# A change to a kernel

A Trainium2 kernel in raw Bass. Each change is traced through the code before it is run; then its result is given, and at the end why.

## The inputs

From the reference program:

~~~python
D_MODEL = 2048
BATCH = 1
SEQ = 256
DEPTH = 1
NSA_HEADS = 16
NSA_KV_GROUPS = 4
NSA_HEAD_DIM = 128
CMP_BLOCK = 32
CMP_STRIDE = 16
SEL_BLOCK = 64
SEL_TOPK = 16
WINDOW = 512
Q_BLOCK = 128
ROPE_THETA = 10000.0
FORCED_SCORE = 1.0e4
SSM_EXPAND = 2
SSM_D_INNER = SSM_EXPAND * D_MODEL
SSM_HEAD_DIM = 64
SSM_HEADS = SSM_D_INNER // SSM_HEAD_DIM
SSM_GROUPS = 8
SSM_STATE = 128
CONV_WIDTH = 4
SSD_CHUNK = 128
XBC_W = SSM_D_INNER + 2 * SSM_GROUPS * SSM_STATE
D_FF = 4 * D_MODEL
EPS = 1e-6
NEG_INF = -1e30
TINY = 1e-30
Q_W = NSA_HEADS * NSA_HEAD_DIM
KV_W = NSA_KV_GROUPS * NSA_HEAD_DIM
NSA_GATE_W = 3 * NSA_HEADS
IN_SIZES = (Q_W, KV_W, KV_W, KV_W, KV_W, KV_W, KV_W, NSA_GATE_W,
            SSM_D_INNER, XBC_W, SSM_HEADS, 2 * D_MODEL)
IN_W = sum(IN_SIZES)
kernel_name = "nsa_mamba2_gated_hybrid_block"
~~~

The reference program's inputs, by name, type and shape:

~~~text
x: float32 [1, 256, 2048]
positions: int32 [1, 256]
norm_mix_w: float32 [1, 2048]
w_in: float32 [1, 2048, 19568]
cmp_pos_k: float32 [1, 32, 128]
cmp_pos_v: float32 [1, 32, 128]
cmp_k_w1: float32 [1, 4096, 128]
cmp_k_w2: float32 [1, 128, 128]
cmp_v_w1: float32 [1, 4096, 128]
cmp_v_w2: float32 [1, 128, 128]
conv_w: float32 [1, 4, 6144]
conv_b: float32 [1, 6144]
dt_bias: float32 [1, 64]
a_log: float32 [1, 64]
ssm_d: float32 [1, 64]
ssm_norm_w: float32 [1, 4096]
w_proj_nsa: float32 [1, 2048, 2048]
w_proj_ssm: float32 [1, 4096, 2048]
w_out: float32 [1, 2048, 2048]
norm_mlp_w: float32 [1, 2048]
w_up: float32 [1, 2048, 8192]
w_down: float32 [1, 8192, 2048]
norm_final_w: float32 [2048]
~~~

## The kernel

This version passes the check below. Parts that the changes do not touch are left out, as marked.

~~~python
from contextlib import ExitStack
import numpy as np
import concourse.bass as bass
from concourse import mybir
F32 = mybir.dt.float32
F32R = mybir.dt.float32r
BF16 = mybir.dt.bfloat16
I32 = mybir.dt.int32
ALU = mybir.AluOpType
ACT = mybir.ActivationFunctionType
AX = mybir.AxisListType
ds = bass.ds
P = 128
S = 256
D = 2048
HD = 128
NH = 16
NG = 4
CMP, STR = 32, 16
NCMP = (S - CMP) // STR + 1
# ... lines 21 to 30 left out
KT = 16
# ... lines 32 to 40 left out
CN1, CSN, CN2, CCB, CCW, CPK, CPV = 0, 16, 48, 64, 112, 304, 336
C_KC, C_VC, C_KS, C_VS, C_KW, C_VW, C_AT = 0, 1, 2, 3, 4, 5, 6
# ... lines 43 to 47 left out
C_PB2 = C_L2 + 6
C_WO = C_PB2 + 4
C_MLP = C_WO + 4
C_END = C_MLP + 32
C_END = C_MLP + 32
E_U, E_KC, E_VC, E_KS, E_KW, E_AT = 0, 4, 5, 6, 7, 8
# ... lines 54 to 60 left out
E_PB2 = E_L2 + 6
E_WO = E_PB2 + 4
E_MLP = E_WO + 4
# ... lines 64 to 69 left out
def build(nc, a, out):
    ctx = ExitStack()
    with ctx:
        def sb(name, shape, dt=F32, c=ctx):
            return c.enter_context(nc.sbuf_tensor(name, shape, dt))
        def sem(name):
            return ctx.enter_context(nc.semaphore(name))
# ... lines 77 to 79 left out
        X7 = ctx.enter_context(nc.psum_tensor("x7", [P, NC], F32))
# ... lines 81 to 83 left out
        LAh = sb("LAh", [P, KT, S], F32R)
        LAl = sb("LAl", [P, KT, S], F32R)
        LBh = sb("LBh", [P, KT, S], F32R)
        LBl = sb("LBl", [P, KT, S], F32R)
# ... lines 88 to 91 left out
        XR = sb("XR", [P, 2, NC])
        Y = sb("Y", [P, 2, NC])
        COLS = sb("COLS", [P, 368])
        identf = sb("identf", [P, P])
# ... lines 96 to 106 left out
        RSX = sb("RSX", [P, 4])
        RS = sb("RS", [P, 4])
# ... lines 109 to 137 left out
        s_pow = sem("rsqrt_ready")
# ... lines 139 to 143 left out
        s_dts = sem("dt_steps_dve")
        s_dta = sem("dt_steps_act")
# ... lines 146 to 151 stand in the diff
        s_kcr = sem("compressed_key_rotated")
        s_vcd = sem("compressed_values_copied")
# ... lines 154 to 183 left out
        s_e3 = sem("y_transposed")
        s_e3a = sem("y_read_by_act")
# ... lines 186 to 192 stand in the diff
        s_fr = sem("final_rsqrt_ready")
        s_fin = [[sem(f"output_ready{t}{n}") for n in range(2)] for t in range(2)]
# ... lines 195 to 197 left out
        def load_group(sp, C, j, w, k0, c0):
# ... lines 199 to 201 left out
            sp.dma_start(raw[:, sl, :, :], w[:, ds(k0 + 2 * j, 2), ds(c0, NC)]).then_inc(s_raw[sl], 16)
        def load_chunk(sp, C, w, k0, c0):
            for j in range(8):
                load_group(sp, C, j, w, k0, c0)
        def split_hi(act, C, j):
# ... lines 207 to 210 left out
            act.activation(hi[:, sl, :, :], raw[:, sl, :, :], ACT.Copy).then_inc(s_hi, 1)
        def split_lo(dve, C, j):
            sl = j % RING
            dve.wait_ge(s_hi, 8 * C + j + 1)
            dve.tensor_tensor(lo[:, sl, :, :], raw[:, sl, :, :], hi[:, sl, :, :].bitcast(F32),
                              ALU.subtract).then_inc(s_lo, 1)
        def slots(eng, split, C, n, hooks, last=False):
            for s in range(n):
                g = s + LEAD
                if not (last and g >= n):
                    split(eng, C + g // 8, g % 8)
                for h in hooks.get(s, ()):
                    h()
        def mm_chunk(pe, C, par, Lh, Ll, hooks, s0=0, need=None, n=NC):
            if not (isinstance(C, int) and C < 2):
                pe.wait_ge(s_acc, C - 1)
            for j in range(8):
                for (se, v) in (need or {}).get(j, ()):
                    pe.wait_ge(se, v)
                mm_group(pe, 8 * C + j, par, j, Lh, Ll, n)
                for h in hooks.get(s0 + j, ()):
                    h()
        def mm_group(pe, g, par, j, Lh, Ll, n=NC):
# ... lines 234 to 273 left out
        def act_split_t(act, e, Lh, k0, wc=None, banks=None, sm=None, done=None):
            for b in range(2):
                act.wait_ge(sm or s_tr, 2 * e + b + 1)
                for c in range(2):
                    ct = 2 * b + c
# ... lines 279 to 282 left out
                    x = act.activation(o, src, ACT.Copy, scale=wc[:, ct:ct + 1] if wc is not None else 1.0)
                x.then_inc(done or s_tra, 1)
        def dve_split_t(dve, e, Lh, Ll, k0, wc=None, banks=None, sa=None, done=None):
            for b in range(2):
                dve.wait_ge(sa or s_tra, 2 * e + b + 1)
                for c in range(2):
                    ct = 2 * b + c
                    dyn = not isinstance(k0, int)
                    o = Ll[:, ds(k0 + ct, 1), :] if dyn else Ll[:, k0 + ct, :]
                    h = Lh[:, ds(k0 + ct, 1), :] if dyn else Lh[:, k0 + ct, :]
# ... lines 293 to 295 left out
                    if wc is None:
                        x = dve.tensor_tensor(o, src, h.bitcast(F32), ALU.subtract)
                    else:
                        x = dve.scalar_tensor_tensor(o, src, wc[:, ct:ct + 1], h.bitcast(F32), ALU.mult, ALU.subtract)
            x.then_inc(done or s_trd, 1)
        def turn_blocks(dve, n, src):
            for t in range(2):
                x = dve.transpose(TBS[n % 2].rearrange("p (b c t j) -> p t c b j", b=4, c=4, t=2)[:, t, :, :, :],
                                  src[:, t, :].rearrange("p (c i b) -> p c b i", c=4, b=4))
            x.then_inc(s_tb, 1)
        def spread_blocks(eng, n, read):
# ... lines 307 to 334 stand in the diff
        XC = XCT[:, 0:4, :]
        TH = XCT[:, 4:8, :]
        XP = XCT[:, :, :].rearrange("p a s -> p (a s)")[:, 0:CMP * NG * NCMP].rearrange(
            "p (i g j) -> p i g j", i=CMP, g=NG)
# ... lines 339 to 348 left out
        KV = view(NG * S, "p (g s) -> p g s", g=NG)
        HT = view(NG * NCMP)
        HS = view(NG * NCMP)
        KCN = view(2 * HD, "p (n d) -> p n d", n=2)[0:NG * NCMP, :, :]
        W2 = view(2 * HD, "p (n d) -> p n d", n=2)
# ... lines 354 to 365 left out
        VCB = GA[0:NCMP, 0, D - NC:D].rearrange("p (g d) -> p g d", g=NG)
        flat_y = Y[:, :, :].rearrange("p t n -> p (t n)")
        PTS = flat_y.rearrange("p (n q) -> p n q", n=2)
        pre = ExitStack()
        TAB = sb("TAB", [P, 2, 3, P], c=pre)
# ... lines 371 to 376 stand in the diff
        maskq = sb("maskq", [P, P], BF16, c=pre)
        GR = sb("GR", [P, NH, 6], c=pre)
# ... lines 379 to 381 left out
        SCB = sb("SCB", [P, 2, NCMP], c=pre)
        EC = sb("EC", [P, 2, NCMP], c=pre)
        PC = sb("PC", [P, 2, P], c=pre)
        CM1 = sb("CM1", [P, 2, NCMP], c=pre)
        CNEG = sb("CNEG", [P, 2, NCMP], c=pre)
# ... lines 387 to 389 left out
        def key_cols(b, g):
            return KG[:, g:g + 2, :, b * P:(b + 1) * P]
        post = ExitStack()
        XTOK = sb("XTOK", [P, 2, NC], c=post)
# ... lines 394 to 396 left out
        NAs = sb("NAs", [P, 2, 8], c=post)
        W = sb("W", [P, 8, 2, P], c=post)
# ... lines 399 to 404 stand in the diff
        CBB = flat_th[:, 0:3 * P].rearrange("p (n l) -> p n l", n=3)
        ST = flat_th[:, NC:2 * NC]
        XD = XTOK
        MG = (Y, XR)
        PT = XC.rearrange("p a s -> p (a s)").rearrange("p (t n) -> p t n", t=2)
# ... lines 410 to 416 stand in the diff
        def heads8(x):
            return x.rearrange("p (h d) -> p h d", h=8)
# ... lines 419 to 428 left out
        def _(sp):
            def load_x(n):
# ... lines 431 to 438 stand in the diff
            load_group(sp, C_KC, 4, w_in, 0, KC0)
            load_x(3)
# ... lines 441 to 447 left out
            for C, c0 in ((C_VC, VC0), (C_KS, KS0), (C_VS, VS0), (C_KW, KW0), (C_VW, VW0)):
                load_chunk(sp, C, w_in, 0, c0)
            with sp.Fori(0, NG) as i:
# ... lines 451 to 466 left out
            for s, (c, j) in enumerate(PAIR):
                sp.wait_ge(s_lo, 8 * C_PB2 + s - RING + 1)
                sp.dma_start(raw[:, s % RING, :, :],
                             w_ss[:, KT + 2 * j:KT + 2 * j + 2, NC * c:NC * (c + 1)]).then_inc(s_raw[s % RING], 16)
            for n in range(2, 4):
                load_chunk(sp, C_PB2 + n, w_ss, KT, NC * n)
            for n in range(4):
                load_chunk(sp, C_WO + n, w_ou, 0, NC * n)
            with sp.Fori(0, 4) as i:
                for k in range(4):
                    load_chunk(sp, C_MLP + 8 * i + k, w_up, 0, D * i + NC * k)
                for k in range(4):
                    load_chunk(sp, C_MLP + 8 * i + 4 + k, w_dn, KT * i, NC * k)
# ... lines 480 to 484 left out
        def _(pool):
            def rms(n, width, o):
# ... lines 487 to 489 left out
                pool.tensor_scalar(VV[:, 0:2], VV[:, 0:2], EPS, None, ALU.add)
                pool.drain()
                pool.tensor_tensor(o, VV[:, 0:2], mhalf[:, 0:2], ALU.pow)
# ... lines 493 to 498 stand in the diff
            pool.memset(PC[:, :, :], 0.0)
            pool.memset(inv[:, 0:2], 1.0 / D)
            pool.memset(inv[:, 2:4], 1.0 / NC)
# ... lines 502 to 512 stand in the diff
            small = [
                (NAT[0:32, 0, :], a["ssm_norm_w"].rearrange("(k p) -> k p", p=P)),
# ... lines 515 to 525 left out
            ] + [(POSI[NCMP * g:NCMP * (g + 1), 2:3],
                  a["positions"][0][STR:S].rearrange("(j i) -> j i", i=STR)[:, STR - 1:STR]) for g in range(NG)]
# ... lines 528 to 541 left out
            pool.wait_ge(s_hid, 1)
# ... lines 543 to 546 left out
            def stage_conv(m, tile):
# ... lines 548 to 550 left out
                pool.tensor_copy(CWs[:, 4, :], COLS[:, ds(tile + CCB, 4)]).then_inc(s_cw, 1)
# ... lines 552 to 554 left out
            with pool.Fori(0, NG) as i:
# ... lines 556 to 559 left out
                for kt in range(2):
                    for b in range(2):
                        pool.tensor_copy(VSs[:, kt, b, :], V_(kt, b)[:, ds(HD * i, HD)]).then_inc(s_stage, 1)
                pool.tensor_copy(VCs[0:NCMP, :].unsqueeze(1), VCB[:, ds(i, 1), :]).then_inc(s_stage, 1)
                stage_conv(i, 32 + 4 * i)
            def stage_scan(g):
                pool.wait_ge(s_e3d, g + 1)
                pool.tensor_copy(NWs[:, :], COLS[:, ds(4 * g + CSN, 4)]).then_inc(s_pg, 1)
# ... lines 568 to 573 left out
            def skip_term(g, e):
                pool.wait_ge(s_trd, e + 1)
                for t in range(2):
                    pool.tensor_tensor(heads8(XD[:, t, :]), heads8(XTOK[:, t, :]),
# ... lines 578 to 582 left out
            def scan_iteration(t, m, e):
                stage_conv(m, 4 * t)
                load_rows(t)
                if not (isinstance(t, int) and t == 0):
                    rms(2 + 2 * t, NC, RS[:, 0:2])
# ... lines 588 to 593 left out
                scan_iteration(5 + i, 9 + i, E_L2 + 2 * i)
            rms(18, NC, RS[:, 0:2])
            pool.wait_ge(s_ey, 8)
# ... lines 597 to 610 stand in the diff
        @block.tensor
        def _(pe):
            pe.wait_ge(s_const, 1)
            pe.wait_ge(s_nw, 16)
            pe.transpose(X6[:, 0:16], NAT[0:16, 4, :], identf[0:16, 0:16]).then_inc(s_colp, 1)
# ... lines 616 to 618 left out
            def small(q):
                pe.wait_ge(s_sml, 2)
                o = X7[0:SMALL, 0:S]
                for k in range(4 * q, 4 * q + 4):
                    wh, wl = LBh[:, k, 0:SMALL], LBl[:, k, 0:SMALL]
                    pe.matmul(o, wh, LAh[:, k, :], start=(k == 0), stop=False)
                    pe.matmul(o, wh, LAl[:, k, :], start=False, stop=False)
                    x = pe.matmul(o, wl, LAh[:, k, :], start=False, stop=(k == KT - 1))
                if q == 3:
                    x.then_inc(s_smm, 1)
            def turn_columns():
                pe.wait_ge(s_small, 16 * N_SMALL)
                pe.wait_ge(s_colc, 1)
                for n, (r, c) in enumerate(((96, 16), (96, 112), (96, 208), (64, 304))):
                    x = pe.transpose(X6[:, c:c + r], NAT[0:r, n, :], identf[0:r, 0:r])
                x.then_inc(s_colp, 1)
            def turn_small():
                pe.wait_ge(s_smt, 1)
                pe.wait_ge(s_vcd, 1)
                for t in range(2):
                    x = pe.transpose(X6[:, SMALL * t:SMALL * (t + 1)], SMT[:, t * P:(t + 1) * P],
                                     identf[0:SMALL, 0:SMALL])
# ... lines 641 to 645 left out
                pe.matmul(X6[:, 0:P], tri[:, :], da, start=True, stop=True)
                pe.matmul(X6[:, P:2 * P], ones[:, :], da, start=True, stop=True).then_inc(s_acs, 1)
            def compress(n):
# ... lines 649 to 658 stand in the diff
                pe.wait_ge(s_colc, 2)
                pe.matmul(X6[0:NG * NCMP, 0:HD], HS[:, :], W2[:, 0, :], start=True, stop=True).then_inc(s_hid, 1)
            def compress_k3():
                pe.wait_ge(s_kcr, 1)
                n = NG * NCMP
                pe.transpose(X6[:, P:P + n], KCN[:, 0, :], identf[0:n, 0:n]).then_inc(s_hid, 1)
            def compress_v2():
                pe.wait_ge(s_hs, 2)
                pe.wait_ge(s_kcr, 2)
                for g in range(NG):
# ... lines 669 to 684 stand in the diff
            mm_chunk(pe, C_KW, 0, LAh, LAl, {0: [turn_small], 6: [cumsum]})
            def turn_cumsums():
                pe.wait_ge(s_dts, 3)
                for t in range(2):
                    x = pe.transpose(X6[0:SH, S + t * P:S + (t + 1) * P], ACS[:, t, :], identf[:, :])
                x.then_inc(s_att, 1)
            mm_chunk(pe, C_VW, 1, LAh, LAl, {0: [turn_cumsums], 2: [lambda: pe_turn(pe, E_KW, Y, [(s_rope, 2)])]})
            pe.wait_ge(s_atc, 1)
            def scores(i, r, e):
# ... lines 694 to 706 left out
                pe.matmul(X7[:, S + NCMP:S + 2 * NCMP], q1, KG[:, i, 0, 2 * P:2 * P + NCMP], start=True, stop=False,
# ... lines 708 to 712 left out
            def turn_probs(i, r, e):
                pe_event(pe, e, [(s_p, 4 * i + r + 1)])
                for b in range(2):
# ... lines 716 to 718 left out
                    pe.transpose(TR[b][:, 384:512], PC[:, b, :], identf[:, :]).then_inc(s_tr, 1)
# ... lines 720 to 753 left out
            def scan_state(g):
                pe.wait_ge(s_cbc, g + 1)
                pe.wait_ge(s_xd, g + 1)
                pe.matmul(X7[:, :], CBB[:, 2, :], XDS[:, :], start=True, stop=True).then_inc(s_st, 1)
# ... lines 758 to 797 left out
            pe.wait_ge(s_acc, C_PB2 - 1)
            for s, (c, j) in enumerate(PAIR):
                if s == 6:
                    pe.wait_ge(s_acc, C_PB2)
# ... lines 802 to 830 left out
        def _(act):
            def take(C, par, o, n=NC, func=ACT.Copy, scale=RSX[:, 0:1]):
                act.wait_ge(s_mm, 8 * C + 8)
                act.activation(o, acc[par][0][:, 0:n], func, scale=scale).then_inc(s_xa, 1)
            def copy_t(e, o):
                act.wait_ge(s_tr, 2 * e + 1)
                act.activation(o, TR[0][:, :].rearrange("p (a s) -> p a s", a=2) if len(o.shape) == 3 else
                               TR[0][:, :].rearrange("p (a k n) -> p a k n", a=2, k=2), ACT.Copy).then_inc(s_tra, 2)
# ... lines 839 to 856 left out
            def sines():
                act.wait_ge(s_ang, 1)
                for half, sc in ((0, -1.0), (1, 1.0)):
                    act.activation(TAB[:, 0, :, 64 * half:64 * half + 64], RR[:, 0, :, :], ACT.Sin, scale=sc).then_inc(s_sin, 1)
                    act.activation(TAB[:, 1, :, 64 * half:64 * half + 64], RR[:, 1, :, :], ACT.Sin).then_inc(s_sin, 1)
            def small_hi():
                act.wait_ge(s_smw, 32)
                act.activation(LBh[:, :, 0:3 * NH], SMG, ACT.Copy).then_inc(s_smh, 1)
                act.activation(LBh[:, :, 3 * NH:SMALL], SMD, ACT.Copy).then_inc(s_smh, 1)
            def copy_small():
                act.wait_ge(s_smm, 1)
                act.activation(SMT, X7[0:SMALL, 0:S], ACT.Copy).then_inc(s_smt, 1)
            def gates_dt():
                act.wait_ge(s_smt, 2)
                act.activation(SM[:, 0, :], X6[:, 0:SMALL], ACT.Copy, scale=RSX[:, 0:1])
                act.drain().then_inc(s_sma, 1)
                act.wait_ge(s_smd, 1)
                act.activation(SM[:, :, 0:3 * NH], SM[:, :, 0:3 * NH], ACT.Tanh, scale=0.5).then_inc(s_dta, 1)
                act.wait_ge(s_small, 16 * N_SMALL)
                act.activation(ROWS[:, 1, :], ROWS[:, 1, :], ACT.Exp).then_inc(s_dta, 1)
            def softplus():
                act.wait_ge(s_dts, 1)
                act.activation(TM[:, 2, :, :], TM[:, 1, :, :], ACT.Exp, scale=-1.0).then_inc(s_dta, 1)
                act.drain()
                act.activation(TM[:, 3, :, :], TM[:, 2, :, :], ACT.Ln, bias=1.0).then_inc(s_dta, 1)
            def copy_cumsums():
                act.wait_ge(s_att, 1)
                act.activation(ACST, X6[0:SH, S:2 * S], ACT.Copy).then_inc(s_atc, 1)
            def decay_ends():
# ... lines 886 to 891 stand in the diff
            def take_kc():
                act.wait_ge(s_rx, 1)
# ... lines 894 to 903 stand in the diff
            slots(act, split_hi, C_VW, 8, {0: [decay_ends, copy_cumsums], 2: [lambda: copy_t(E_KW, key_cols(1, 0))],
                                           7: [lambda: take(C_VW, 1, V_(0, 1))]})
            def exps(n):
                act.wait_ge(s_nm, n + 1)
                for k in range(4):
                    b = k % 2
                    o = PB[:, S * b:S * (b + 1)] if k < 2 else PB[:, 512 + P * b:512 + P * (b + 1)]
                    src = X6[:, S * b:S * (b + 1)] if k < 2 else X7[:, P * b:P * (b + 1)]
                    act.activation(o, src, ACT.Exp, scale=SCALE, bias=NM[:, k:k + 1], accum_out=SUM[:, k:k + 1])
                act.activation(EC[:, :, :], SCB[:, :, :], ACT.Exp).then_inc(s_ex, 1)
            def copy_probs(e):
                act.wait_ge(s_tr, 2 * e + 1)
                act.activation(PTS[:, 0, :], TR[0][:, :], ACT.Copy).then_inc(s_tra, 2)
            def head_out(h, e):
                act.wait_ge(s_tr, 2 * e + 2)
                act.activation(LBh[:, ds(h, 1), :], TR[0][:, 0:S].unsqueeze(1), ACT.Copy).then_inc(s_tra, 2)
            def conv(e, m):
                act.wait_ge(s_cw, 2 * m + 2)
                act.wait_ge(s_xs, m + 1)
                for b in range(2):
                    act.wait_ge(s_tr, 2 * e + b + 1)
                    act.activation(TH[:, 2 * b:2 * b + 2, :], TR[b][:, :].rearrange("p (a s) -> p a s", a=2), ACT.Copy)
                    for c in range(2):
                        ct = 2 * b + c
                        x = act.activation(XC[:, ct, :], TR[b][:, c * S:(c + 1) * S], ACT.Identity,
                                           scale=CWs[:, 3, ct:ct + 1], bias=CWs[:, 4, ct:ct + 1])
# ... lines 930 to 937 left out
            def gate_second(C, G, c0):
                act.wait_ge(s_acc, C + 1)
                act.activation(G[:, 1, ds(c0, NC)], G[:, 1, ds(c0, NC)], ACT.Tanh, scale=0.5).then_inc(s_gt, 1)
# ... lines 941 to 962 left out
            def take_z(C, par, t):
                take(C, par, ZR[:, 0, :])
                act.wait_ge(s_acc, C + 1)
                act.activation(ZT[:, :, :], ZR[:, :, :], ACT.Tanh, scale=0.5).then_inc(s_zt, 1)
            def token_rows(e):
                for t in range(2):
                    act.wait_ge(s_tr, 2 * e + t + 1)
                    act.activation(XTOK[:, t, :], TR[t][:, :], ACT.Copy).then_inc(s_tra, 1)
# ... lines 971 to 973 left out
            def scan_state(g):
                act.wait_ge(s_st, g + 1)
                act.activation(ST[:, :], X7[:, :], ACT.Copy).then_inc(s_stc, 1)
# ... lines 977 to 980 left out
            def scan_norm(g):
                act.wait_ge(s_pow, g + 2)
                for t in range(2):
                    x = act.activation(Y[:, t, :], Y[:, t, :], ACT.Copy, scale=RS[:, t:t + 1])
                act.drain().then_inc(s_yn, 1)
            def scan_split(g, k0):
                act.wait_ge(s_pg, g + 1)
                act_split_t(act, g, LBh, k0, NWs, banks=(X6, X7), sm=s_e3, done=s_e3a)
            def scan_hooks(g, k0):
                return {2: [lambda: scan_exp(g, 0)], 3: [lambda: scan_exp(g, 1), lambda: scan_state(g)], 9: [lambda: scan_squares(g)],
                        10: [lambda: scan_norm(g)], 12: [lambda: scan_split(g, k0)]}
            def scan_iteration(C, par, e, m, g=None, k0=None):
                hk = scan_hooks(g, k0) if g is not None else {}
                hk[7] = [lambda: take(C, par, XR[:, 0, :])]
                hk[8] = [lambda: conv(e, m)]
                hk[12] = hk.get(12, []) + [lambda: conv_tanh(m)]
                hk[15] = [lambda: take_z(C + 1, (par + 1) % 2, m), lambda: token_rows(e + 1)]
                slots(act, split_hi, C, 16, hk)
# ... lines 999 to 1001 left out
            with act.Fori(0, 2) as i:
                slots(act, split_hi, C_PB1 + 2 * i, 16, {})
            with act.Fori(0, 3) as i:
# ... lines 1005 to 1012 stand in the diff
                    act.activation(XC[:, 2 * t:2 * t + 2, :].rearrange("p a s -> p (a s)"), H[:, t, NC * n:NC * (n + 1)],
                                   ACT.Square, accum_out=SS2[:, t, n:n + 1]).then_inc(s_ss, 1)
# ... lines 1015 to 1032 stand in the diff
                mlp(i)
            mlp(3, last=True)
            for t in range(2):
# ... lines 1036 to 1038 left out
            for t, n in ((0, 0), (1, 1)):
                act.wait_ge(s_hw, t + 4)
                act.wait_ge(s_fr, t + 1)
                act.activation(GB[:, t, HALF[n]], GB[:, t, HALF[n]], ACT.Copy, scale=RS[:, t:t + 1]).then_inc(s_fin[t][n], 1)
# ... lines 1043 to 1045 left out
        def _(dve):
            def take(C, par, o, xa, n=NC):
                dve.wait_ge(s_xa, xa)
                dve.tensor_scalar(o, acc[par][1][:, 0:n], RSX[:, 1:2], None, ALU.mult).then_inc(s_acc, 1)
            def copy_t(e, o):
                dve.wait_ge(s_tr, 2 * e + 2)
                dve.tensor_copy(o, TR[1][:, :].rearrange("p (a s) -> p a s", a=2) if len(o.shape) == 3 else
                                TR[1][:, :].rearrange("p (a k n) -> p a k n", a=2, k=2)).then_inc(s_trd, 1)
            def rope():
# ... lines 1055 to 1063 left out
                dve.tensor_tensor(Y[:, :, :], Y[:, :, :], T2, ALU.add).then_inc(s_rope, 1)
# ... lines 1065 to 1094 left out
            def reduce_angles(f):
                steps = [(KK, ANG, 1.0 / two_pi, 0.25 * f), (KK, KK, 1.0, 12582912.0), (KK, KK, 1.0, -12582912.0)]
                for o, i_, m, ad in steps:
                    dve.drain()
                    dve.tensor_scalar(o[:, :, :], i_[:, :, :], m, ad, ALU.mult, ALU.add)
                r = RR[:, f, :, :]
                for prev, c in ((ANG[:, :, :], c1), (r, c2), (r, c3)):
                    dve.drain()
                    dve.scalar_tensor_tensor(r, KK[:, :, :], -c, prev, ALU.mult, ALU.add)
                dve.drain()
                dve.tensor_scalar(r, r, 0.5 * np.pi * f, None, ALU.add)
                dve.drain()
                dve.tensor_scalar(r, r, lim, -lim, ALU.min, ALU.max)
                if f:
                    dve.drain().then_inc(s_ang, 1)
# ... lines 1110 to 1119 left out
            def softplus():
# ... lines 1121 to 1142 left out
                dve.scalar_tensor_tensor(DT[:, :, :], x0, 0.0, ln, ALU.max, ALU.add)
# ... lines 1144 to 1146 left out
            def cumsums():
# ... lines 1148 to 1150 left out
                dve.tensor_tensor(DST[:, :], X6[:, P:P + SH], ACS[:, 0, :], ALU.subtract).then_inc(s_dts, 1)
            def blocks(n, e, c):
                copy_t(e, KV[:, 2:4, :])
                dve.wait_ge(s_tra, 2 * e + 2)
                dve.drain()
                q = KV[:, :, :].rearrange("p g (j i) -> p g j i", i=STR)
                for h in range(2):
                    x = dve.tensor_tensor(XP[:, STR * h:STR * (h + 1), :, :].rearrange("p i g j -> p g j i"), q[:, :, h:h + NCMP, :],
# ... lines 1159 to 1164 stand in the diff
            def key_rope():
                n = NG * NCMP
                dve.wait_ge(s_hid, 2)
                dve.tensor_scalar(KCN[:, 0, :], X6[0:n, 0:HD], 0.5, None, ALU.mult)
# ... lines 1169 to 1174 left out
                dve.tensor_tensor(KCN[:, 0, :], KCN[:, 0, :], KCN[:, 1, :], ALU.add).then_inc(s_kcr, 1)
            def key_copy():
                dve.wait_ge(s_hid, 3)
                dve.tensor_copy(KG[:, :, 0, 2 * P:2 * P + NCMP], X6[:, P:P + NG * NCMP].rearrange("p (g j) -> p g j", g=NG)).then_inc(s_kcr, 1)
            def value_copy():
                dve.wait_ge(s_hid, 5)
                dve.tensor_scalar(VCB[:, :, :].rearrange("p g d -> p (g d)"), X6[0:NCMP, :], 0.5, None, ALU.mult).then_inc(s_vcd, 1)
            def take_rope(C, par, xa):
                take(C, par, XR[:, 1, :], xa)
                dve.drain()
                rope()
            def small_lo():
                for n, (c0, c1, src) in enumerate(((0, 3 * NH, SMG), (3 * NH, SMALL, SMD))):
                    dve.wait_ge(s_smh, n + 1)
                    dve.tensor_tensor(LBl[:, :, c0:c1], src, LBh[:, :, c0:c1].bitcast(F32), ALU.subtract).then_inc(s_sml, 1)
            def take_kc():
                dve.wait_ge(s_rx, 1)
# ... lines 1192 to 1203 stand in the diff
                                           7: [lambda: take(C_VW, 1, V_(1, 1), C_VW + 1)]})
            def maxima(n):
                dve.wait_ge(s_sc, n + 1)
                dve.tensor_reduce(MX[:, 0:2], X6[:, :].rearrange("p (b k) -> p b k", b=2), AX.X, ALU.max)
                dve.tensor_reduce(MX[:, 2:4], X7[:, 0:S].rearrange("p (b k) -> p b k", b=2), AX.X, ALU.max)
                dve.tensor_tensor(SCB[:, :, :], X7[:, S:S + 2 * NCMP].rearrange("p (t j) -> p t j", t=2), CNEG[:, :, :], ALU.add)
# ... lines 1210 to 1214 left out
                dve.scalar_tensor_tensor(SCB[:, :, :], SCB[:, :, :], SCALE, NM[:, 4:6].unsqueeze(2).broadcast_to([P, 2, NCMP]),
                                         ALU.mult, ALU.add).then_inc(s_nm, 1)
            def scale_probs(n):
# ... lines 1218 to 1220 left out
                dve.tensor_reduce(SUM[:, 4:6], EC[:, :, :], AX.X, ALU.add)
# ... lines 1222 to 1237 left out
            def head_out(h, e):
                dve.wait_ge(s_tra, 2 * e + 2)
                dve.tensor_tensor(LBl[:, ds(h, 1), :], TR[0][:, 0:S].unsqueeze(1), LBh[:, ds(h, 1), :].bitcast(F32),
                                  ALU.subtract).then_inc(s_trd, 1)
# ... lines 1242 to 1249 left out
            def conv_out(m, o):
                dve.wait_ge(s_ct, m + 1)
                dve.scalar_tensor_tensor(o, TH[:, :, :], 1.0, XC[:, :, :], ALU.add, ALU.mult).then_inc(s_xs, 1)
# ... lines 1253 to 1302 left out
            def scan_first(g):
# ... lines 1304 to 1306 left out
                dve.tensor_copy(CBB[:, 2, :], X7[:, 2 * P:3 * P]).then_inc(s_cbc, 1)
# ... lines 1308 to 1310 left out
            def scan_y0(g):
                dve.wait_ge(s_y0, g + 1)
                dve.wait_ge(s_xdd, 2 * g + 2)
                dve.tensor_tensor(Y[:, 0, :], X7[:, :], XD[:, 0, :], ALU.add).then_inc(s_y0d, 1)
# ... lines 1315 to 1337 left out
            def scan_iteration(C, par, e, m, xa, t, g=None, k0=None):
# ... lines 1339 to 1344 left out
                hk[15] = [lambda: take(C + 1, (par + 1) % 2, ZR[:, 1, :], xa + 2), lambda: scan_inputs(t, e + 1)]
                slots(dve, split_lo, C, 16, hk)
            def add_gated(groups, par, cols, o, T):
                dve.wait_ge(s_mm, groups)
                for t in range(2):
                    x = dve.tensor_tensor(T[:, t, :], acc[par][t][:, :], GB[:, t, cols], ALU.mult)
                x.then_inc(s_acc, 1)
                dve.drain()
                return dve.tensor_tensor(GA[:, :, cols] if o is None else o[:, :, :], GA[:, :, cols], T[:, 0:2, :], ALU.add)
# ... lines 1354 to 1356 left out
            with dve.Fori(0, 2) as i:
                C = C_PB1 + 2 * i
                slots(dve, split_lo, C, 16, {7: [lambda: add_gated(8 * C + 8, C_PB1 % 2, ds(2 * NC * i, NC), None, PT)],
# ... lines 1360 to 1362 left out
            def merge(n, groups):
                add_gated(groups, (C_PB2 + n) % 2, slice(NC * n, NC * n + NC), MG[n % 2], MG[n % 2])
                dve.drain()
                turn_blocks(dve, n, MG[n % 2])
            hk = last_hooks(scan_hooks(7, 12))
# ... lines 1368 to 1377 stand in the diff
                for t in range(2):
                    x = dve.tensor_tensor(H[:, t, NC * n:NC * (n + 1)], acc[par][t][:, :], H[:, t, NC * n:NC * (n + 1)], ALU.add)
# ... lines 1380 to 1382 left out
                turn_blocks(dve, n, H[:, :, NC * n:NC * (n + 1)])
            dve.wait_ge(s_hr, 32)
# ... lines 1385 to 1392 stand in the diff
                dve.tensor_reduce(SS[:, 0:2], SS2[:, :, :], AX.X, ALU.add)
# ... lines 1394 to 1402 stand in the diff
                dve.drain()
                turn_blocks(dve, n, Y)
# ... lines 1405 to 1410 left out
            def mlp(i, last=False, first=False):
                C, e = C_MLP + 8 * i, E_MLP + 4 * i
# ... lines 1413 to 1425 stand in the diff
                mlp(i)
            mlp(3, last=True)
            c3 = slice(3 * NC, 4 * NC)
            def last_variance(t):
                dve.wait_ge(s_ss, SS_WO + 7 + t)
                dve.tensor_reduce(SS[:, t:t + 1], SS2[:, t, :], AX.X, ALU.add)
                dve.drain()
                dve.tensor_scalar(VV[:, t:t + 1], SS[:, t:t + 1], 1.0 / D, EPS, ALU.mult, ALU.add).then_inc(s_v, 1)
            for t, done, v in ((0, s_l0, 1), (1, s_mm, 8 * C_END)):
                dve.wait_ge(done, v)
                dve.tensor_tensor(H[:, t, c3], acc[(C_END - 1) % 2][t][:, :], H[:, t, c3], ALU.add).then_inc(s_la, 1)
# ... lines 1437 to 1439 left out
            for t, n in ((0, 1), (1, 0)):
                dve.wait_ge(s_fr, t + 1)
                dve.tensor_scalar(GB[:, t, HALF[n]], GB[:, t, HALF[n]], RS[:, t:t + 1], None, ALU.mult).then_inc(s_fin[t][n], 1)
# ... lines 1443 to 1464 left out
~~~

## The check

Each version is built for the chip and then run in the instruction-level simulator with its race detector on. The run must end, and the outputs must be finite and agree with the reference within bounds. A version can fail by a data race, a semaphore race, a deadlock, NaN or inf, wrong values, a read of memory that it has not written, or a refusal by the build. The simulator fills memory that was never written with NaN and refuses most reads of bytes that still belong to an earlier tile.

## Change 1, to the kernel above

~~~diff
--- before.py
+++ after.py
@@ -146,6 +146,9 @@
         s_acs = sem("cumulative_sums")
         s_rope = sem("rotated")
         s_xp = sem("compression_blocks_ready")
+        s_cmp = sem("compression_halves_multiplied")
+        s_cpa = sem("first_compression_half_copied")
+        s_cpd = sem("second_compression_half_copied")
         s_hid = sem("compression_products")
         s_hta = sem("compression_tanh")
         s_hs = sem("compression_hidden_ready")
@@ -186,7 +189,7 @@
         s_e3d = sem("y_read_by_dve")
         s_hr = sem("residual_landed")
         s_tb = sem("blocks_turned")
-        s_sp = sem("turned_blocks_spread")
+        s_sp = [sem(f"turned_blocks_spread{n}") for n in range(2)]
         s_hw = sem("residual_weighted")
         s_l0 = sem("last_rows_multiplied")
         s_la = sem("last_rows_added")
@@ -307,28 +310,28 @@
             eng.wait_ge(s_tb, n + 1)
             eng.wait_ge(s_trd, read)
             for a in range(4):
-                eng.dma_start(TS[:, S * a:S * (a + 1)], TBS[n % 2][32 * a:32 * (a + 1), :].rearrange("i (b n) -> i b n", b=4)).then_inc(s_sp, 16)
-        def spread(ct=None):
-            v = TS[:, :].rearrange("p (a m j) -> p m a j", a=4, j=32)
+                eng.dma_start(TSS[n % 2][:, S * a:S * (a + 1)], TBS[n % 2][32 * a:32 * (a + 1), :].rearrange("i (b n) -> i b n", b=4)).then_inc(s_sp[n % 2], 16)
+        def spread(n, ct=None):
+            v = TSS[n % 2].rearrange("p (a m j) -> p m a j", a=4, j=32)
             return v if ct is None else v[:, 2 * ct:2 * ct + 2, :, :]
         def tokens(L, k0, n=4):
             return L[:, k0:k0 + n, :].rearrange("p c (t a j) -> p (c t) a j", t=2, a=4)
-        def act_split_s(act, n, Lh, k0, wc=None):
-            act.wait_ge(s_sp, 64 * (n + 1))
+        def act_split_s(act, n, Lh, k0, wc=None, later=0):
+            act.wait_ge(s_sp[n % 2], 64 * (n // 2 + 1) + later)
             if wc is None:
-                x = act.activation(tokens(Lh, k0), spread(), ACT.Copy)
+                x = act.activation(tokens(Lh, k0), spread(n), ACT.Copy)
             else:
                 for ct in range(4):
-                    x = act.activation(tokens(Lh, k0 + ct, 1), spread(ct), ACT.Copy, scale=wc[:, ct:ct + 1])
+                    x = act.activation(tokens(Lh, k0 + ct, 1), spread(n, ct), ACT.Copy, scale=wc[:, ct:ct + 1])
             x.then_inc(s_tra, 2)
-        def dve_split_s(dve, e, Lh, Ll, k0, wc=None):
+        def dve_split_s(dve, n, e, Lh, Ll, k0, wc=None):
             dve.wait_ge(s_tra, 2 * e + 2)
             if wc is None:
-                x = dve.tensor_tensor(tokens(Ll, k0), spread(), tokens(Lh, k0).bitcast(F32), ALU.subtract)
+                x = dve.tensor_tensor(tokens(Ll, k0), spread(n), tokens(Lh, k0).bitcast(F32), ALU.subtract)
             else:
                 for ct in range(4):
                     for t in range(2):
-                        x = dve.scalar_tensor_tensor(tokens(Ll, k0 + ct, 1)[:, t, :, :], spread(ct)[:, t, :, :], wc[:, ct:ct + 1],
+                        x = dve.scalar_tensor_tensor(tokens(Ll, k0 + ct, 1)[:, t, :, :], spread(n, ct)[:, t, :, :], wc[:, ct:ct + 1],
                                                      tokens(Lh, k0 + ct, 1)[:, t, :, :].bitcast(F32), ALU.mult, ALU.subtract)
             x.then_inc(s_trd, 1)
         XCT = sb("XCT", [P, 8, S])
@@ -371,6 +374,8 @@
         KG = sb("KG", [P, NG, 2, 2 * P + CROW], c=pre)
         V3 = sb("V", [P, 3, NC], c=pre)
         PB = sb("PB", [P, 768], c=pre)
+        CHF = PB[:, 0:P]
+        FOLD = PB[:, P:P + NG * NCMP]
         VSs = sb("VSs", [P, 2, 2, HD], c=pre)
         VCs = sb("VCs", [P, HD], c=pre)
         identb = sb("identb", [P, P], BF16, c=pre)
@@ -399,6 +404,7 @@
         ZT = sb("ZT", [P, 2, NC], c=post)
         TB = sb("TB", [P, 2 * NC], c=post)
         TS = W[:, 0:4, :, :].rearrange("p h c l -> p (h c l)")
+        TSS = (TS, XTOK[:, :, :].rearrange("p t n -> p (t n)"))
         TBS = (TB[:, :], W[:, 4:8, :, :].rearrange("p h c l -> p (h c l)"))
         post.close()
         flat_th = TH.rearrange("p a s -> p (a s)")
@@ -410,7 +416,7 @@
         ZR = XR
         block = ctx.enter_context(nc.Block())
         def last_hooks(hooks):
-            last = {12: 11, 13: 11}
+            last = {8: 6, 9: 7, 10: 8, 12: 9, 13: 9}
             return {last.get(s, s): h for s, h in hooks.items()}
         def heads4(x):
             return x.rearrange("p (h d) -> p h d", h=4)
@@ -431,8 +437,8 @@
                 sp.dma_start(GA[:, :, NC * n:NC * (n + 1)], x_rows[:, :, NC * n:NC * (n + 1)]).then_inc(s_x[n], 16)
             load_x(0)
             load_group(sp, C_KC, 0, w_in, 0, KC0)
+            load_x(1)
             load_group(sp, C_KC, 1, w_in, 0, KC0)
-            load_x(1)
             load_group(sp, C_KC, 2, w_in, 0, KC0)
             load_x(2)
             load_group(sp, C_KC, 3, w_in, 0, KC0)
@@ -493,6 +499,7 @@
                 pool.drain().then_inc(s_pow, 1)
             pool.memset(identf[:, :], 0.0)
             pool.memset(zz[:, :], 0.0)
+            pool.memset(CHF[:, :], 0.0)
             pool.memset(ones[:, :], 1.0)
             pool.memset(mhalf[:, :], -0.5)
             pool.memset(VCs[:, :], 0.0)
@@ -502,11 +509,13 @@
             pool.memset(POSI[:, :], 0)
             pool.drain()
             pool.affine_select(identf[:, :], identf[:, :], [[-1, P]], ALU.not_equal, 1.0, base=0, channel_multiplier=1)
+            pool.drain()
             pool.affine_select(tri[:, :], ones[:, :], [[1, P]], ALU.is_ge, 0.0, base=0, channel_multiplier=-1)
             pool.affine_select(maskq[:, :], zz[:, :], [[-1, P]], ALU.is_ge, NEG, base=0, channel_multiplier=1)
             cm = [[P, 2], [-STR, NCMP]]
             one30 = ones[:, 0:2 * NCMP].rearrange("p (t j) -> p t j", t=2)
             zero30 = zz[:, 0:2 * NCMP].rearrange("p (t j) -> p t j", t=2)
+            pool.tensor_tensor(FOLD[:, :], identf[:, 0:NG * NCMP], identf[:, 64:64 + NG * NCMP], ALU.add)
             pool.affine_select(CM1[:, :, :], one30, cm, ALU.is_ge, 0.0, base=1 - CMP, channel_multiplier=1)
             pool.affine_select(CNEG[:, :, :], zero30, cm, ALU.is_ge, NEG, base=1 - CMP, channel_multiplier=1)
             pool.drain().then_inc(s_const, 1)
@@ -597,14 +606,14 @@
             for t in range(2):
                 pool.dma_start(H[:, t, :], x_rows[:, t, :]).then_inc(s_hr, 16)
             for n in range(4):
-                spread_blocks(pool, n, E_PB2 + n)
+                spread_blocks(pool, n, E_PB2 + max(n - 1, 0))
             pool.dma_start(GA[:, 0, :], a["norm_final_w"].partition_broadcast(P)).then_inc(s_wf, 16)
             for n in range(4):
-                spread_blocks(pool, 4 + n, E_WO + n)
+                spread_blocks(pool, 4 + n, E_WO + n - 1)
             pool.wait_ge(s_v, 1)
             pool.tensor_tensor(RS[:, 2:4], VV[:, 0:2], mhalf[:, 0:2], ALU.pow).then_inc(s_pow, 1)
             for n in range(16):
-                spread_blocks(pool, 8 + n, E_MLP + n)
+                spread_blocks(pool, 8 + n, E_MLP + n - 1)
             for t in range(2):
                 pool.wait_ge(s_v, t + 2)
                 pool.tensor_tensor(RS[:, t:t + 1], VV[:, t:t + 1], mhalf[:, 0:1], ALU.pow).then_inc(s_fr, 1)
@@ -649,10 +658,15 @@
                 pe.wait_ge(s_xp, n + 1)
                 pe.wait_ge(s_w1[n], 64)
                 w = w1v[n][:, :, :].rearrange("p t n -> p (t n)")
-                for i in range(CMP):
-                    x = pe.matmul(X7[:, 0:NG * NCMP], w[:, HD * i:HD * (i + 1)],
-                                  XP[:, i, :, :].rearrange("p g j -> p (g j)"), start=(i == 0), stop=(i == CMP - 1))
-                x.then_inc(s_hid, 1)
+                for i in range(STR):
+                    for r, k in ((0, i), (64, STR + i)):
+                        x = pe.matmul(X7[r:r + NG * NCMP, P:2 * P], XP[:, k, :, :].rearrange("p g j -> p (g j)"),
+                                      w[:, HD * k:HD * (k + 1)], start=(i == 0), stop=(i == STR - 1), tile_position=(0, r))
+                x.then_inc(s_cmp, 1)
+            def compress_fold(n):
+                pe.wait_ge(s_cpa, n + 1)
+                pe.wait_ge(s_cpd, n + 1)
+                pe.matmul(X7[:, 0:NG * NCMP], CHF[:, :], FOLD[:, :], start=True, stop=True).then_inc(s_hid, 1)
             def compress_k2():
                 pe.wait_ge(s_hs, 1)
                 pe.wait_ge(s_w2, 32)
@@ -669,16 +683,21 @@
                     x = pe.matmul(X6[0:NCMP, HD * g:HD * (g + 1)], HS[:, NCMP * g:NCMP * (g + 1)], W2[:, 1, :],
                                   start=True, stop=True)
                 x.then_inc(s_hid, 1)
+            def warm(n):
+                for _ in range(n):
+                    pe.transpose(X7[:, 0:P], identf[:, :], identf[:, :])
+            warm(9)
             turn_x(0)
+            warm(5)
             turn_x(1)
             mm_chunk(pe, C_KC, 0, LAh, LAl, {0: [lambda: turn_x(2)], 3: [lambda: turn_x(3)]},
                      need={0: [(s_trd, 1)], 2: [(s_trd, 2)], 4: [(s_trd, 3)], 6: [(s_trd, 4)]})
             mm_chunk(pe, C_VC, 1, LAh, LAl, {0: [turn_columns], 2: [lambda: pe_turn(pe, E_KC, XR, [(s_acc, C_KC + 1)])],
-                                             6: [lambda: compress(0)]})
-            mm_chunk(pe, C_KS, 0, LAh, LAl, {0: [compress_k2],
+                                             6: [lambda: compress(0)], 7: [lambda: compress_fold(0)]})
+            mm_chunk(pe, C_KS, 0, LAh, LAl, {1: [compress_k2],
                                              2: [lambda: pe_turn(pe, E_VC, XR, [(s_acc, C_VC + 1)])],
-                                             4: [compress_k3], 6: [lambda: compress(1)]})
-            mm_chunk(pe, C_VS, 1, LAh, LAl, {0: [compress_v2],
+                                             4: [compress_k3], 6: [lambda: compress(1)], 7: [lambda: compress_fold(1)]})
+            mm_chunk(pe, C_VS, 1, LAh, LAl, {1: [compress_v2],
                                              2: [lambda: pe_turn(pe, E_KS, Y, [(s_rope, 1)])],
                                              3: [lambda: small(0)], 4: [lambda: small(1)], 5: [lambda: small(2)],
                                              6: [lambda: small(3)]})
@@ -886,6 +905,9 @@
                 act.wait_ge(s_dts, 3)
                 act.activation(DST[:, :], DST[:, :], ACT.Exp).then_inc(s_dta, 1)
                 act.activation(EA1[:, :], ACS[:, 1, :], ACT.Exp).then_inc(s_dta, 1)
+            def first_half(n):
+                act.wait_ge(s_cmp, n + 1)
+                act.activation(CHF[0:NG * NCMP, :], X7[0:NG * NCMP, P:2 * P], ACT.Copy).then_inc(s_cpa, 1)
             def hidden(n, cnt):
                 act.wait_ge(s_hid, cnt)
                 act.activation(HT[:, :], X7[:, 0:NG * NCMP], ACT.Tanh, scale=0.5).then_inc(s_hta, 1)
@@ -894,10 +916,8 @@
                 take(C_KC, 0, XR[:, 0, :])
             slots(act, split_hi, C_KC, 8, {2: [lambda: split_x(3)], 3: [lambda: squares_of_x(0)], 4: [lambda: squares_of_x(1)],
                                            7: [take_kc]})
-            slots(act, split_hi, C_VC, 8, {2: [lambda: copy_t(E_KC, KV[:, 0:2, :])], 5: [sines], 6: [lambda: hidden(0, 1)],
-                                           7: [lambda: take(C_VC, 1, XR[:, 0, :])]})
-            slots(act, split_hi, C_KS, 8, {2: [lambda: copy_t(E_VC, KV[:, 0:2, :])], 6: [lambda: hidden(1, 4)],
-                                           7: [lambda: take(C_KS, 0, XR[:, 0, :])]})
+            slots(act, split_hi, C_VC, 8, {2: [lambda: copy_t(E_KC, KV[:, 0:2, :])], 5: [sines], 6: [lambda: first_half(0)], 7: [lambda: take(C_VC, 1, XR[:, 0, :]), lambda: hidden(0, 1)]})
+            slots(act, split_hi, C_KS, 8, {2: [lambda: copy_t(E_VC, KV[:, 0:2, :])], 6: [lambda: first_half(1)], 7: [lambda: take(C_KS, 0, XR[:, 0, :]), lambda: hidden(1, 4)]})
             slots(act, split_hi, C_VS, 8, {0: [small_hi], 2: [lambda: copy_t(E_KS, key_cols(0, 0))],
                                            7: [lambda: take(C_VS, 1, V_(0, 0)), copy_small]})
             slots(act, split_hi, C_KW, 8, {1: [gates_dt], 2: [softplus], 7: [lambda: take(C_KW, 0, XR[:, 0, :])]})
@@ -1005,8 +1025,8 @@
                 scan_iteration(C_L2 + 2 * i, C_L2 % 2, E_L2 + 2 * i, 9 + i, i + 4, 4 * i)
             hk = last_hooks(scan_hooks(7, 12))
             slots(act, split_hi, C_PB2, 16, hk)
-            slots(act, split_hi, C_PB2 + 2, 8, {0: [lambda: act_split_s(act, 0, LAh, 0)], 3: [lambda: act_split_s(act, 1, LAh, 4)]})
-            slots(act, split_hi, C_PB2 + 3, 8, {3: [lambda: act_split_s(act, 2, LAh, 8)]})
+            slots(act, split_hi, C_PB2 + 2, 8, {2: [lambda: act_split_s(act, 0, LAh, 0)], 5: [lambda: act_split_s(act, 1, LAh, 4)]})
+            slots(act, split_hi, C_PB2 + 3, 8, {5: [lambda: act_split_s(act, 2, LAh, 8)]})
             def residual_squares(C, n):
                 act.wait_ge(s_acc, C + 1)
                 for t in range(2):
@@ -1015,18 +1035,20 @@
             for n in range(4):
                 w = COLS[:, CN2 + 4 * n - 4:CN2 + 4 * n]
                 slots(act, split_hi, C_WO + n, 8,
-                      {3: [lambda: act_split_s(act, n + 3, LBh, 4 * n - 4, w) if n else act_split_s(act, 3, LAh, 12)], 7: [lambda: residual_squares(C_WO + n, n)]})
-            act.wait_ge(s_pow, 10)
+                      {4 + (n > 0): [lambda: act_split_s(act, n + 3, LBh, 4 * n - 4, w) if n else act_split_s(act, 3, LAh, 12)], 7: [lambda: residual_squares(C_WO + n, n)]})
+            def first_rows(C, par):
+                act.wait_ge(s_pow, 10)
+                take(C, par, XR[:, 0, :], func=ACT.Relu, scale=RS[:, 2:3])
             def mlp(i, last=False, first=False):
                 C, e = C_MLP + 8 * i, E_MLP + 4 * i
                 hk = {}
                 for k in range(4):
-                    hk[8 * k + 7] = [lambda k=k: take(C + k, (C_MLP + k) % 2, XR[:, 0, :], func=ACT.Relu, scale=RS[:, 2:3])]
-                    hk[8 * k + 11] = [lambda k=k: act_split_s(act, 8 + 4 * i + k, LAh, 4 * k)]
+                    hk[8 * k + 7] = [lambda k=k: first_rows(C + k, (C_MLP + k) % 2)]
+                    hk[8 * k + 11] = [lambda k=k: act_split_s(act, 8 + k, LAh, 4 * k, later=128 * i)]
                     if last and k < 3:
                         hk[8 * k + 39] = [lambda k=k: residual_squares(C + 4 + k, k)]
                 if first:
-                    hk[3] = [lambda: act_split_s(act, 7, LBh, 12, COLS[:, CN2 + 12:CN2 + 16])]
+                    hk[4] = [lambda: act_split_s(act, 7, LBh, 12, COLS[:, CN2 + 12:CN2 + 16])]
                 slots(act, split_hi, C, 64, hk, last)
             mlp(0, first=True)
             with act.Fori(1, 3) as i:
@@ -1159,6 +1181,9 @@
                                           COLS[:, c + STR * h:c + STR * (h + 1)].unsqueeze(1).unsqueeze(1).broadcast_to([P, NG, NCMP, STR]),
                                           ALU.add)
                 dve.drain().then_inc(s_xp, 1)
+            def second_half(n):
+                dve.wait_ge(s_cmp, n + 1)
+                dve.tensor_copy(CHF[64:64 + NG * NCMP, :], X7[64:64 + NG * NCMP, P:2 * P]).then_inc(s_cpd, 1)
             def hidden(n):
                 dve.wait_ge(s_hta, n + 1)
                 dve.scalar_tensor_tensor(HS[:, :], HT[:, :], 1.0, X7[:, 0:NG * NCMP], ALU.add, ALU.mult).then_inc(s_hs, 1)
@@ -1192,12 +1217,11 @@
                 take(C_KC, 0, XR[:, 1, :], C_KC + 1)
             slots(dve, split_lo, C_KC, 8, {2: [lambda: split_x(3)], 7: [take_kc]})
             slots(dve, split_lo, C_VC, 8, {1: [columns], 2: [lambda: blocks(0, E_KC, CPK)], 3: [angles, lambda: reduce_angles(0)],
-                                           4: [lambda: reduce_angles(1)], 6: [lambda: hidden(0)],
-                                           7: [lambda: take(C_VC, 1, XR[:, 1, :], C_VC + 1)]})
+                                           4: [lambda: reduce_angles(1)], 6: [lambda: second_half(0)], 7: [lambda: take(C_VC, 1, XR[:, 1, :], C_VC + 1), lambda: hidden(0)]})
             dve.wait_ge(s_sin, 4)
-            slots(dve, split_lo, C_KS, 8, {1: [key_rope], 2: [lambda: blocks(1, E_VC, CPV)], 5: [key_copy],
-                                           6: [lambda: hidden(1)], 7: [lambda: take_rope(C_KS, 0, C_KS + 1)]})
-            slots(dve, split_lo, C_VS, 8, {1: [value_copy, small_lo], 2: [lambda: copy_t(E_KS, key_cols(0, 2))],
+            slots(dve, split_lo, C_KS, 8, {2: [key_rope], 3: [lambda: blocks(1, E_VC, CPV)], 5: [key_copy],
+                                           6: [lambda: second_half(1)], 7: [lambda: take_rope(C_KS, 0, C_KS + 1), lambda: hidden(1)]})
+            slots(dve, split_lo, C_VS, 8, {1: [small_lo], 2: [value_copy, lambda: copy_t(E_KS, key_cols(0, 2))],
                                            7: [lambda: take(C_VS, 1, V_(1, 0), C_VS + 1)]})
             slots(dve, split_lo, C_KW, 8, {1: [gates_dt], 3: [softplus], 6: [cumsums], 7: [lambda: take_rope(C_KW, 0, C_KW + 1)]})
             slots(dve, split_lo, C_VW, 8, {2: [lambda: copy_t(E_KW, key_cols(1, 2))],
@@ -1368,10 +1392,10 @@
             hk[13] = hk.get(13, []) + [lambda: merge(0, 8 * C_PB2 + 14)]
             hk[15] = [lambda: merge(1, 8 * C_PB2 + 16)]
             slots(dve, split_lo, C_PB2, 16, hk)
-            slots(dve, split_lo, C_PB2 + 2, 8, {0: [lambda: dve_split_s(dve, E_PB2, LAh, LAl, 0)],
-                                                3: [lambda: dve_split_s(dve, E_PB2 + 1, LAh, LAl, 4)],
+            slots(dve, split_lo, C_PB2 + 2, 8, {2: [lambda: dve_split_s(dve, 0, E_PB2, LAh, LAl, 0)],
+                                                5: [lambda: dve_split_s(dve, 1, E_PB2 + 1, LAh, LAl, 4)],
                                                 7: [lambda: merge(2, 8 * C_PB2 + 24)]})
-            slots(dve, split_lo, C_PB2 + 3, 8, {3: [lambda: dve_split_s(dve, E_PB2 + 2, LAh, LAl, 8)],
+            slots(dve, split_lo, C_PB2 + 3, 8, {5: [lambda: dve_split_s(dve, 2, E_PB2 + 2, LAh, LAl, 8)],
                                                 7: [lambda: merge(3, 8 * C_PB2 + 32)]})
             def add_residual(C, par, n):
                 dve.wait_ge(s_mm, 8 * C + 8)
@@ -1385,8 +1409,8 @@
             for n in range(4):
                 w = COLS[:, CN2 + 4 * n - 4:CN2 + 4 * n]
                 slots(dve, split_lo, C_WO + n, 8,
-                      {3: [lambda: dve_split_s(dve, E_WO + n - 1, LBh, LBl, 4 * n - 4, w) if n else
-                           dve_split_s(dve, E_PB2 + 3, LAh, LAl, 12)],
+                      {4 + (n > 0): [lambda: dve_split_s(dve, n + 3, E_WO + n - 1, LBh, LBl, 4 * n - 4, w) if n else
+                           dve_split_s(dve, 3, E_PB2 + 3, LAh, LAl, 12)],
                        7: [lambda: add_residual(C_WO + n, (C_WO + n) % 2, n), lambda: turn_residual(n)]})
             def row_variance(n):
                 dve.wait_ge(s_ss, n)
@@ -1394,9 +1418,9 @@
                 dve.drain()
                 dve.tensor_scalar(VV[:, 0:2], SS[:, 0:2], 1.0 / D, EPS, ALU.mult, ALU.add).then_inc(s_v, 1)
             row_variance(SS_WO)
-            dve.wait_ge(s_pow, 10)
             def mlp_rows(n, C, par, xa):
                 dve.wait_ge(s_xa, xa)
+                dve.wait_ge(s_pow, 10)
                 dve.tensor_scalar(XR[:, 1, :], acc[par][1][:, :], RS[:, 3:4], 0.0, ALU.mult, ALU.max).then_inc(s_acc, 1)
                 dve.drain()
                 dve.tensor_tensor(Y[:, :, :], XR[:, :, :], XR[:, :, :], ALU.mult)
@@ -1413,13 +1437,13 @@
                 hk = {}
                 for k in range(4):
                     hk[8 * k + 7] = [lambda k=k: mlp_rows(k, C + k, (C_MLP + k) % 2, XA_UP + 4 * i + k + 1)]
-                    hk[8 * k + 11] = [lambda k=k: dve_split_s(dve, e + k, LAh, LAl, 4 * k)]
+                    hk[8 * k + 11] = [lambda k=k: dve_split_s(dve, k, e + k, LAh, LAl, 4 * k)]
                     if not last or k < 3:
                         hk[8 * k + 39] = [lambda k=k: add_residual(C + 4 + k, (C_MLP + k) % 2, k)]
                     if last and k < 3:
                         hk[8 * k + 39].append(lambda k=k: weigh(k))
                 if first:
-                    hk[3] = [lambda: dve_split_s(dve, E_WO + 3, LBh, LBl, 12, COLS[:, CN2 + 12:CN2 + 16])]
+                    hk[4] = [lambda: dve_split_s(dve, 7, E_WO + 3, LBh, LBl, 12, COLS[:, CN2 + 12:CN2 + 16])]
                 slots(dve, split_lo, C, 64, hk, last)
             mlp(0, first=True)
             with dve.Fori(1, 3) as i:
~~~

### Trace

1. Hunks in order.
- Semaphores `s_cmp`, `s_cpa`, `s_cpd` are added; `s_sp` becomes a pair.
- Spreads write `TSS[n % 2]`; both split helpers take the turn number.
- `CHF` = `PB[:, 0:128]` and `FOLD` = `PB[:, 128:188]`; `TSS[1]` is `XTOK`.
- `last_hooks` moves 8, 9, 10, 12, 13 to 6, 7, 8, 9, 9.
- `load_x(1)` moves one place earlier. Pool zeroes `CHF`, drains after `identf`, and builds `FOLD`.
- Spread waits on `s_trd` drop by one.
- `compress` makes two column-tiled halves in `X7[.., 128:256]`; `compress_fold` adds them into `X7[:, 0:60]`. `warm` transposes write `X7[:, 0:128]`.
- ACT and DVE gain `first_half` and `second_half`; `hidden` moves to slot 7. `key_rope`, `blocks(1)` and `value_copy` move one slot later.
- Late splits move to other slots; the `s_pow` waits move into the row hooks.

2. Is the compression arithmetic right? NCMP = (256-32)/16+1 = 15, so 60 columns. For i=0, r=0 uses k=0 and r=64 uses k=16; for i=7, k=7 and 23; for i=15, k=15 and 31. All 32 blocks occur once. Stationary `XP[:, k]` is [128,60] and moving `w` is [128,128], so the output is [60,128] at partitions 0 and 64. The fold gives out[d, c] = sum over rows of `CHF[row, d]` times `FOLD[row, c]`. `FOLD` has ones at rows c and 64+c, so the sum is both halves, transposed back to [128,60] as `hidden` expects.

3. Do rows 60–63 and 124–127 of `CHF` hold NaN? The fold reads all 128. `pool.memset(CHF[:, :], 0.0)` writes them before `s_const`, on which PE waits. The copies cover rows 0–59 and 64–123 only. ACT and DVE write `CHF` after `s_cmp`, itself behind PE's `s_const` wait.

4. Is `FOLD` built from a finished `identf`? The Trainium skill's GPSIMD page says consecutive Pool instructions are no barrier between cores. Here each core reads its own partitions, and the new `pool.drain()` stands between the writer and the reader. The slice 64:124 lies within 128.

5. Do the two open groups clear each other's bits? They interleave in one bank, each with a start at i=0. The Trainium skill's PSUM page makes the cleared region the bank times the quadrants written: 60 rows from 0 cover quadrants 0–1, and 60 rows from 64 cover quadrants 2–3. They are disjoint. `tile_position=(0, r)` matches both output starts; K is 128 from partition 0.

6. Do `first_half` and `second_half` collide in X7's bank? Both wait only on `s_cmp`, so they overlap. ACT reads quadrants 0–1, DVE quadrants 2–3; the bank × quadrant rule allows it. PE's next X7 write is the fold, after `s_cpa` and `s_cpd`.

7. Second trip. `compress(1)` overwrites X7 once `s_xp` is 2. DVE increments that by a drain in `blocks(1)`, after `hidden(0)`, which waited on ACT's `s_hta`; all X7 readers are finished. XP is rewritten by `blocks(1)` after `s_hta`, hence after the fold and all of `compress(0)`. `first_half(1)` rewrites `CHF` after `s_cmp` 2, behind fold 0 on PE. `small(0)` writes X7 at C_VS slot 3, after `compress_v2` waited `s_hs` 2, which DVE's last X7 read increments.

8. Counts of `s_hid`: fold 0 gives 1, k2 gives 2, k3 gives 3, fold 1 gives 4, v2 gives 5. The waits on ACT and DVE are 1, 2, 3, 4, 5 in `hidden(0,1)`, `key_rope`, `key_copy`, `hidden(1,4)` and `value_copy`, and Pool waits for 1. They agree.

9. Is there a cycle? In C_VC, PE does group 6, `compress(0)`, group 7, then the fold. ACT and DVE at slot 6 have already split group 6+LEAD, then wait `s_cmp`. Slot 7 takes the accumulator at `s_mm`, which group 7 raises before the fold, then `hidden` waits for the fold. No edge points backward. In C_KS, k2 follows group 1 and needs `s_hs` 1 from C_VC's slot 7; DVE's key_rope at slot 2 then unblocks k3 at PE hook 4, and `key_copy` is at slot 5. `blocks(1)` at 3 precedes PE hook 6. In C_VS, v2 at hook 1 precedes DVE slot 2, whose value copy then lets `turn_small` run. This order has no cycle.

10. `warm` reads `identf` after `pe.wait_ge(s_const, 1)` and writes X7 before any printed reader. The swapped `load_x(1)` keeps its own semaphore `s_x[n]`.

11. Can spread n overwrite an unread `TSS[n % 2]`? Event e leaves `s_trd` at e+1. Spread 2 waits E_PB2+1, so split 0 is done; spread 3 waits E_PB2+2, so split 1 is done. Spread 4 waits E_WO-1 = E_PB2+3, so split 2 is done. Spread 8 waits E_MLP-1, so split 6 is done, and spread 23 waits E_MLP+14, so split 21 is done. Each DVE split waits on ACT's `s_tra`, so both readers are covered.

12. Can different increments satisfy one `s_sp` wait? On each parity, spread n+2 is issued only after split n, so one spread of four DMAs is in flight: 64 per trip. Split 0 waits 64, split 3 waits 128, split 7 waits 256. For MLP, 8+k at k=0 gives 320, plus 128·i; at i=1, n=12 needs 64·7=448, which equals 320+128. At i=3, k=3: 64·6+384=768=64·12, right for n=23.

13. Is TBS rewritten under a live DMA? DVE turns 2 in C_PB2+2 slot 7 after split 0 at slot 2. Turn 3 comes after split 1, turn 4 in C_WO slot 7 after splits 2 and 3. In MLP, turn 9 at slot 15 follows split 7 at slot 4. Each split implies the corresponding DMAs landed.

14. Is `XTOK` free at spread 1? It waits `s_tb` 2, from `merge(1)` at DVE slot 15, after the last scan's hooks. `scan_y0` reads `XD` and waits on `s_xdd` for Pool's skip term. The last reads are on left-out lines, but DVE issues its own earlier, and they feed y, which DVE consumes before merging. Whether H or GB overlaps XTOK is on left-out lines; nothing printed shows it.

15. Does GA's overwrite by `norm_final_w` still wait? Its guard is now `s_tb` 4 in spread 3, reached only after `merge(3)` read GA and drained.

16. Does moving `s_pow` break anything? Pool's `s_v` wait follows spread 7, which needs `s_tb` 8 and split 6, both before `row_variance`. ACT and DVE use RS only at slot 7, behind `s_pow` 10; split 7 at slot 4 needs no RS.

17. Does `last_hooks` drop a hook? On ACT, {2,3,9,10,12} becomes {2,3,7,8,9}, distinct and in order. The DVE and PE dictionaries are left out; with a key 6 beside 8, a key 7 beside 9, or a key 12 beside 13, one hook list would be lost. The merges are added after the mapping, at 13 and 15. This stays open.

18. Weighing. No printed line yields a fault. The riskiest new access is the pair of parallel X7 reads, closed by disjoint quadrants and by `pe.wait_ge(s_cpa, n + 1)` with its partner. The remaining risk lies in the unseen hook keys and in aliases of XTOK. The forecast is a pass.

Verdict before the run: it passes the check (chance of passing: 77 in 100).

### Result

The version passed the check. It also gave the right result on a Trainium2 chip.

## Why change 1 passed

A near version failed with a semaphore race:

~~~text
SemaphoreRace: Pool (I-2030) increments semaphore 187:turned_blocks_spread from 64 to 80 and is not ordered after Activation (I-14082)'s wait for it >= 64, which can be met by Pool (I-2024) (incremented it to 16), Pool (I-2025) (incremented it to 32), Pool (I-2026) (incremented it to 48), Pool (I-2027) (incremented it to 64) and also by Pool (I-2025) (incremented it to 32), Pool (I-2026) (incremented it to 48), Pool (I-2027) (incremented it to 64) and this update: on hardware the wait may pass after either.
~~~

From that version to this one:

~~~diff
--- before.py
+++ after.py
@@ -190,5 +190,5 @@
         s_hr = sem("residual_landed")
         s_tb = sem("blocks_turned")
-        s_sp = sem("turned_blocks_spread")
+        s_sp = [sem(f"turned_blocks_spread{n}") for n in range(2)]
         s_hw = sem("residual_weighted")
         s_l0 = sem("last_rows_multiplied")
@@ -311,5 +311,5 @@
             eng.wait_ge(s_trd, read)
             for a in range(4):
-                eng.dma_start(TSS[n % 2][:, S * a:S * (a + 1)], TBS[n % 2][32 * a:32 * (a + 1), :].rearrange("i (b n) -> i b n", b=4)).then_inc(s_sp, 16)
+                eng.dma_start(TSS[n % 2][:, S * a:S * (a + 1)], TBS[n % 2][32 * a:32 * (a + 1), :].rearrange("i (b n) -> i b n", b=4)).then_inc(s_sp[n % 2], 16)
         def spread(n, ct=None):
             v = TSS[n % 2].rearrange("p (a m j) -> p m a j", a=4, j=32)
@@ -317,6 +317,6 @@
         def tokens(L, k0, n=4):
             return L[:, k0:k0 + n, :].rearrange("p c (t a j) -> p (c t) a j", t=2, a=4)
-        def act_split_s(act, n, Lh, k0, wc=None):
-            act.wait_ge(s_sp, 64 * (n + 1))
+        def act_split_s(act, n, Lh, k0, wc=None, later=0):
+            act.wait_ge(s_sp[n % 2], 64 * (n // 2 + 1) + later)
             if wc is None:
                 x = act.activation(tokens(Lh, k0), spread(n), ACT.Copy)
@@ -1045,5 +1045,5 @@
                 for k in range(4):
                     hk[8 * k + 7] = [lambda k=k: first_rows(C + k, (C_MLP + k) % 2)]
-                    hk[8 * k + 11] = [lambda k=k: act_split_s(act, 8 + 4 * i + k, LAh, 4 * k)]
+                    hk[8 * k + 11] = [lambda k=k: act_split_s(act, 8 + k, LAh, 4 * k, later=128 * i)]
                     if last and k < 3:
                         hk[8 * k + 39] = [lambda k=k: residual_squares(C + 4 + k, k)]
~~~

The easiest break was the relaxed spread order. Before the change, spread 1 waited for `s_trd` at E_PB2+1, so split 0 had finished. Now `E_PB2 + max(n - 1, 0)` gives E_PB2 for both n = 0 and n = 1, so eight DMAs of two spreads may be in flight.

The near version counts them all on one semaphore. Its message shows ACT's wait for 64 met by I-2024 to I-2027, or by I-2025 to I-2027 plus I-2030, likely a DMA of spread 1. The message fits the rule for equal DMA increments like these: one that the wait does not count must be ordered after the wait or after the increments that the wait counts. The Trainium skill's DMA page supports it: DMAs in flight together on one semaphore can fill a count before the data has landed, hence one semaphore per in-flight slot.

The passing version uses `.then_inc(s_sp[n % 2], 16)`. The next spread of the same parity is n+2. It waits for split n, which waited for spread n, so each parity has at most four DMAs in flight. The wait `64 * (n // 2 + 1) + later` counts one parity: 64 for n = 0, 320 for n = 8, and 768 for n = 23, where the call passes 11 and `later` is 384. The same `s_trd` waits keep unread `TSS` halves from being overwritten.

The trace in hindsight. The forecast was right. Steps 11 and 12 decided it: the buffer waits, then the per-parity semaphore counts.

Step 1, "Spread waits on `s_trd` drop by one": false for spread 0, which stays at E_PB2.
Step 16, "spread 7, which needs `s_tb` 8 and split 6": it waits for E_WO+2, left by split 5.
Step 16, "use RS only at slot 7": the row hooks are at slots 7, 15, 23 and 31, and the closing scales use RS too; slot 7 is only the first use there.

Steps 14 and 17 rested on left-out lines. The pass shows no detected conflict over `XTOK` and no lost hook that spoils the result; the chip run gave the right result as well.

To carry over. When a second buffer lets two DMA transfers be in flight together and a wait is for one of them alone, check that each buffer has its own semaphore and that every such wait, loop offset included, counts only that buffer's increments.
